# A change to a kernel

A Trainium2 kernel in raw Bass. Each change is traced through the code before it is run; then its result is given, and at the end why.

## The inputs

From the reference program:

~~~python
D_MODEL = 1024
BATCH = 1
SEQ = 512
DEPTH = 1
SB_HEADS = 8
SB_HEAD_DIM = 64
SB_WIDTH = SB_HEADS * SB_HEAD_DIM
SB_BLOCK = 128
GLA_HEADS = 4
GLA_DK = 64
GLA_DV = 128
GLA_KW = GLA_HEADS * GLA_DK
GLA_VW = GLA_HEADS * GLA_DV
GLA_RANK = 16
GLA_TAU = 16.0
GLA_CHUNK = 64
D_FF = 2816
CONV_WIDTH = 3
EPS = 1e-6
IN_SIZES = (SB_WIDTH, SB_WIDTH, SB_WIDTH,
            GLA_KW, GLA_KW, GLA_VW, GLA_VW,
            GLA_RANK,
            D_MODEL, D_MODEL)
IN_TOTAL = sum(IN_SIZES)
DEPTH_2 = 2
N_MIXERS = 2
N_A_LAYERS = (DEPTH_2 + 1) // 2
N_B_LAYERS = DEPTH_2 // 2
CHUNK = 128
GATE_WIDTH = D_MODEL
GATE_GROUPS = 8
GATE_GROUP_DIM = GATE_WIDTH // GATE_GROUPS
WINDOW_DILATIONS = ((128, 1), (512, 4), (2048, 16))
N_DIL_GROUPS = len(WINDOW_DILATIONS)
ATT_HEADS = 8
HEAD_DIM = 64
ATT_WIDTH = ATT_HEADS * HEAD_DIM
N_BUCKETS = 32
MAX_EXACT = N_BUCKETS // 2
REL_MAX_DISTANCE = max(w for w, _ in WINDOW_DILATIONS)
D_FF_2 = 4 * D_MODEL
NEG_INF = -1e30
def setup_inputs(seed=0):
    out = dict(first_inputs(seed))
    for name, value in second_inputs(seed + 1).items():
        if name != "x":
            out[name + "_2"] = value
    return out
def setup_inputs(seed=0):
    import zlib
    import numpy as np
    out = dict(_drawn_inputs(seed))
    spreads = {}
    factors = {'b_gate': 8.0,
     'b_alpha': 2.968,
     'gla_norm_g': 6.777,
     'norm_ffn_g': 3.176,
     'conv_b': 8.0,
     'a_ln_g_2': 2.889,
     'a_ln_b_2': 7.053}
    for name, (base, spread) in spreads.items():
        noise = np.random.default_rng([zlib.crc32(name.encode()), seed]).standard_normal(out[name].shape)
        drawn = base * np.exp(spread * noise) if base else spread * noise
        out[name] = __import__('jax').numpy.asarray(drawn.astype(out[name].dtype))
    for name, factor in factors.items():
        out[name] = (out[name] * factor).astype(out[name].dtype)
    return out
~~~

## The kernel

This version passes the check below. Parts that the changes do not touch are left out, as marked.

~~~python
import math
from contextlib import ExitStack
import numpy as np
import concourse.bass as bass
from concourse import mybir
F32 = mybir.dt.float32
F32R = mybir.dt.float32r
ALU = mybir.AluOpType
ACT = mybir.ActivationFunctionType
AX = mybir.AxisListType.X
P = 128
T = 512
D = 1024
KD = D // P
EPS = 1e-6
NT = T // P
FF = 2816
KF = FF // P
FF2 = 4096
SLOTS = 4
LOOK = SLOTS - 1
UT = 8
DH = 64
VG = 128
GCH = 64
TAU = 16.0
NEG = -1e30
OFF_Q, OFF_K, OFF_V = 0, 512, 1024
OFF_GQ, OFF_GK, OFF_GV, OFF_GR, OFF_GA = 1536, 1792, 2048, 2560, 3072
OFF_G0 = 3088
OFF_G1 = OFF_G0 + D
GLA_PLAN = [("q", 0), ("decay", 0), ("k", 0), ("cumulate", 0), ("va", 0), ("scale", 0), ("vb", 0), ("gate", 0),
            ("turn", 0), ("gate", 1), ("states", 0), ("gate", 2), ("q", 1), ("decay", 1), ("k", 1), ("outputs", 0),
            ("cumulate", 1), ("va", 1), ("norms", 0), ("normed", 0), ("scale", 1), ("vb", 1), ("normed", 1),
            ("gate", 3), ("turn", 1), ("gate", 4), ("states", 1), ("gate", 5), ("outputs", 1),
            ("gate", 6), ("norms", 1), ("gate", 7)]
GLA_UNITS = [e for e in GLA_PLAN if e[0] in ("q", "k", "va", "vb", "gate")]
N_GLA, N_SB = len(GLA_UNITS), 24
SB_R, SB_G, SB_Q, SB_V, SB_PAIR = 3, 4, 6, 8, 6
STREAM = [("ga", 1), ("gla", N_GLA), ("sb", N_SB), ("branch", 8), ("wout", 8), ("ffin", 2 * KF), ("ffout", 3 * KD),
          ("cgv", 8), ("cgu", 8), ("cgout", 8),
          ("up00", 16), ("down00", 16), ("up01", 16), ("down01", 16),
          ("dil", 36), ("dilout", 4),
          ("up10", 16), ("down10", 16), ("up11", 16), ("down11", 16)]
U0 = {}
NU = 0
for _name, _n in STREAM:
    U0[_name] = NU
    NU += _n
A0 = {}
NA = 0
# ... lines 52 to 54 left out
    A0[_name] = NA
    NA += _n
X_SPLITS = ["wout", "final1", "cgout", "down01", "dilout"]
SQUARES = ["start", "wout", "ffout", "final1", "cgout", "down01", "dilout", "down11"]
# ... lines 59 to 63 left out
for _name, _c in [("ogla", 4), ("osb", 4), ("y", 8), ("ffin", KF), ("v", 4), ("ug", 8), ("up00", 16), ("up01", 16),
                  ("dilo", 4), ("up10", 16), ("up11", 16)]:
    R0[_name] = _n
    _n += _c
G_MIX, G_FFN, G_FIN, G_MIX2, G_MLP2, G_FIN2, G_BG = 0, 1, 2, 3, 5, 7, 8
C_CONV = 80
C_BA = C_CONV + 4 * KF
C_GG = C_BA + 2
NP = C_GG + 4
BRANCH_BANKS = (4, 0, 1, 3)
CG_BANKS = (2, 3, 4, 5), (6, 7, 2, 3)
CO = {0: 0, 1: 512, 3: 896, 2: 1024}
CW = 1280
LOGIT = 512
DEN, NMAX, ROW = 2 * DH, 2 * DH + 2, 2 * DH + 4
TICKS = 4
STEPS = 32
DIL_UNITS = 36
LOGITS_AT, TURN_AT, SUMS_AT = {}, {}, {}
V_TURN_AT, V_SPLIT_AT = {}, {}
PERMUTE_AT, RESCALE_AT, WEIGHTS_AT = {}, {}, {}
# ... lines 85 to 101 left out
OUT_TURN_AT = {64: 0, 100: 1, 137: 2}
OUT_SPLIT_AT = {65: 0, 101: 1, 138: 2}
PART_AT = {TICKS * DIL_UNITS + _m: _m for _m in range(8)}
OUT_UNIT_AT = {150: 0, 151: 1, 152: 2}
PART_BANKS = {4: 7, 5: 3, 6: 4, 7: 5}
LAST_PARTS = (0, 1, 4, 5, 2, 6, 3, 7)
UP_BANKS = (2, 6)
LAST_TICK = TICKS * DIL_UNITS + KD + 1
HEAD_ROWS = slice(0, 64), slice(64, 128)
def step_of(n):
    return n // 8, n // 4 % 2, n % 4
def at(base, i=None, step=0):
    return base if i is None else i * step + base
class Chain:
    def __init__(self, eng, sem):
        self.eng, self.sem, self.n, self.i, self.step = eng, sem, 0, None, 0
    def __call__(self, ins):
        self.n += 1
        ins.then_inc(self.sem, 1)
        self.eng.wait_ge(self.sem, at(self.n, self.i, self.step))
    def loop(self, i, step, start=0):
        self.n -= start * step
        self.i, self.step, self.first = i, step, self.n
    def end(self, turns):
        assert self.n == self.first + self.step, (self.n - self.first, self.step)
        self.n = self.first + self.step * turns
        self.i = None
def build(nc, wst, xT, prm, cst, wup, wsT, bs, lngb, rb, onehot, fdram, out):
    es = ExitStack()
    with es:
        def sb(name, shape, dt=F32, st=es):
            return st.enter_context(nc.sbuf_tensor(name, shape, dt))
        def sem(name):
            return es.enter_context(nc.semaphore(name))
# ... lines 136 to 139 left out
        xhi = sb("xhi", [P, KD, T], F32R)
        xlo = sb("xlo", [P, KD, T], F32R)
        par = sb("par", [P, NP])
        con = sb("con", [P, 4, P])
        ident, ones = con[:, 0, :], con[:, 3, :]
        trir = sb("trir", [P, 2, P], F32R)
        rbc = sb("rbc", [P, T])
        rtmp = sb("rtmp", [P, T])
        ssum = sb("ssum", [P, T])
        sq = sb("sq", [P, 2, T])
        eps = sb("eps", [P, 1])
        rtok = sb("rtok", [P, NT])
        PS = es.enter_context(nc.psum_tensor("ps", [P, 8 * T], F32))
        def bank(b, n=1):
            return PS[:, b * T:(b + n) * T]
        with ExitStack() as m1:
            o_gla = sb("o_gla", [P, 4, T], F32, m1)
            gate_a = sb("gate_a", [P, KD, T], F32, m1)
            with ExitStack() as m:
                ga = sb("ga", [16, T], F32, m)
                wu = sb("wu", [16, 2 * P], F32, m)
                smask = sb("smask", [P, T], F32, m)
                gf = sb("gf", [P, 4, T], F32, m)
                gst = sb("gst", [P, 8, P], F32, m)
                gatt = sb("gatt", [P, 2, T], F32, m)
                gt = sb("gt", [P, 8, T], F32, m)
                gqk = sb("gqk", [P, 4, T], F32R, m)
# ... lines 167 to 206 left out
        with ExitStack() as m:
# ... lines 208 to 227 left out
            orr = [oro, orm[:, 0, :, :], orm[:, 1, :, :], dqk[:, 1, 0:2, :]]
        def gate(f):
            return gate_a[:, f, :] if f < KD else gate_b[:, f - KD, :]
        def ogla_pair(k):
            return (sqk[:, 2 * k, :], sqk[:, 2 * k + 1, :]) if k < 2 else (xhi[:, 4 + k, :], xlo[:, 4 + k, :])
        def bias_of(p):
            return (bias_a if p < 2 else bias_b)[:, 2 * (p % 2):2 * (p % 2) + 2, :]
        def part_bank(m):
            return bank(PART_BANKS.get(m, (A0["dilout"] + m) % 2))
        def out_pair(j):
            return orr[j][:, 0, :], orr[j][:, 1, :]
        def step_bank(n):
            return bank(4 + n % 2).rearrange("p (x c) -> p x c", x=2)
        def sum_halves():
            both = bank(6)[:, 0:2 * P].rearrange("p (x h d) -> p x h d", x=2, h=2)
            return both[:, :, 0, :], both[:, :, 1, :]
        def step_out(n):
            p, part, t = step_of(n)
            o = oA[:, t, p, 0:DEN] if part else oB[:, 3 - t, p, 0:DEN]
            return o.rearrange("p (x d) -> p x d", x=2)
        def first_col(n):
            return P if step_of(n)[1:] == (1, 0) else 0
        def weigh(eng, p, parts):
            return [eng.tensor_tensor(o, o, cAB[:, k, :, p, :].unsqueeze(3).to_broadcast([P, NT, 2, DH]), ALU.mult)
                    for k, o in ((k, tile[:, :, p, 0:DEN].rearrange("p t (x d) -> p t x d", d=DH)) for k, tile in parts)]
        def hl(tile, k):
            return tile[:, 0, k, :], tile[:, 1, k, :]
        s_raw = [sem("raw0_loaded"), sem("raw1_loaded")]
        s_hi = sem("unit_hi_done")
        s_split = sem("unit_split_done")
        s_unit = sem("unit_multiplied")
        s_par = sem("params_loaded")
        s_h0 = [sem(f"h{m}_loaded") for m in range(KD)]
        s_pin = sem("decay_inputs_loaded")
        s_con = sem("constants_made")
        s_free = sem("acc_bank_free")
        s_xhi = sem("x_hi_done")
        s_x = sem("x_split_done")
        s_sqd = sem("square_done")
        s_ss = sem("square_summed")
        s_nmm = sem("mean_square_multiplied")
        s_nsq = sem("rms_done")
        s_rb = sem("inverse_rms_done")
        s_rbb = sem("inverse_rms_spread")
        s_r = sem("operand_split_done")
# ... lines 273 to 331 left out
        def sbank(x, n):
            return bank((2, 3, 4, 7)[2 * x + n % 2])[:, (n // 2) * P:(n // 2 + 1) * P]
        def mm3(pe, o, w, x, first, done, **kw):
            pe.matmul(o, w[0], x[0], start=first, stop=False, **kw)
            pe.matmul(o, w[1], x[0], start=False, stop=False, **kw)
            return pe.matmul(o, w[0], x[1], start=False, stop=done, **kw)
        def mm3_heads(pe, heads, first, done=()):
            for i, (a, b) in enumerate(((0, 0), (1, 0), (0, 1))):
                for x, (o, w, v) in enumerate(heads):
                    ins = pe.matmul(o, w[a], v[b], start=first and i == 0, stop=i == 2, skip_group_check=True)
                    if i == 2 and done:
                        ins.then_inc(done[0], 1)
        @block.sync
        def _(sp):
            sp.dma_start(raw[:, 0, :], wst[0]).then_inc(s_raw[0], 16)
            sp.dma_start(raw[:, 1, :], wst[1]).then_inc(s_raw[1], 16)
            sp.wait_ge(s_split, 1)
            sp.dma_start(raw[:, 0, :], wst[2]).then_inc(s_raw[0], 16)
            with sp.Fori(0, (NU - 3) // 2, 1) as i:
                for j in range(2):
                    n = 3 + j
                    sp.wait_ge(s_split, at(n - 1, i, 2))
                    sp.dma_start(raw[:, n % 2, :], wst[2 * i + n]).then_inc(s_raw[n % 2], 16)
            for m in range(KD):
                sp.wait_ge(s_fin, m + 1)
                sp.dma_start(out[m], h[:, m, :]).then_inc(s_out, 16)
            sp.wait_ge(s_out, 16 * KD)
        @block.tensor
        def _(pe):
            def unit_ready(u, i=None, s=0):
                pe.wait_ge(s_split, at(u + 1, i, s))
            def w_tile(slot, t, n=P):
                return whi[:, slot, t * P:t * P + n], wlo[:, slot, t * P:t * P + n]
            def acc_wait(a, i=None, s=0):
                if a >= 2:
                    pe.wait_ge(s_free, at(a - 1, i, s))
            def x_tile(k):
                return xhi[:, k, :], xlo[:, k, :]
            def dense(u, a, groups, xs, i=None, us=0, as_=0, tick=None, banks=(0, 1), free=False):
                flat = [(g, t) for g, ts in enumerate(groups) for t in ts]
                for n, (g, (j, t, k)) in enumerate(flat):
                    if n == 0 or flat[n - 1][1][0] != j:
                        unit_ready(u + j, i, us)
                    first = n == 0 or flat[n - 1][0] != g
                    end = n + 1 == len(flat) or flat[n + 1][0] != g
                    if first and not free:
                        acc_wait(a + g - (len(banks) - 2), i, as_)
                    ins = mm3(pe, bank(banks[(a + g) % len(banks)]), w_tile((u + j) % SLOTS, t), xs(k), first, end)
                    if n + 1 == len(flat) or flat[n + 1][1][0] != j:
                        ins.then_inc(s_unit, 1)
                    if tick and n % 2:
                        tick(n // 2)
            def full(n_units):
                return [[(j, k, k) for k in range(UT)] for j in range(n_units)]
            def fresh(xs, made, count):
                def tile(k):
                    pe.wait_ge(made, count + k + 1)
                    return xs(k)
                return tile
            def loop(name, turns, nu, groups, xs, made, count, before=None, done=0):
                u, a, g = U0[name], A0[name], len(groups)
                assert nu % SLOTS == 0 and g % 2 == 0
                if done:
                    dense(u, a + done, groups[done:], xs, free=True)
                else:
                    dense(u, a, groups[:1], fresh(xs, made, count))
                    if before:
                        norm(before)
                    dense(u, a + 1, groups[1:], xs)
                with pe.Fori(1, turns, 1) as i:
                    dense(u, a, groups, xs, i, nu, g)
            def norm(name):
                pe.wait_ge(s_ss, S0[name] + KD)
                pe.matmul(bank(7), ones, ssum[:, :], start=True, stop=True).then_inc(s_nmm, 1)
            pe.wait_ge(s_con, 2)
            pe.wait_ge(s_par, 32)
            dense(U0["ga"], A0["ga"], full(1), fresh(x_tile, s_x, 0))
            norm("start")
            def decay(p):
                if p == 0:
                    pe.wait_ge(s_pin, 32)
                pe.wait_ge(s_gdv, 5 if p else 1)
                pe.matmul(bank(7), wu[:, p * P:(p + 1) * P], ga[:, :], start=True, stop=True).then_inc(s_gdm, 1)
            def turn(p):
                pe.wait_ge(s_free, A0["gla"] + GLA_UNITS.index(("vb", p)) + 1)
                pe.wait_ge(s_gdc, 3 * p + 3)
                if p:
# ... lines 419 to 424 left out
                for t in range(NT):
                    c = slice(t * P, (t + 1) * P)
                    mm3_heads(pe, [(bank(5 + x)[:, c], (gqk[r, 2, c], gqk[r, 3, c]), (gqk[r, 0, c], gqk[r, 1, c]))
                                   for x, r in enumerate(HEAD_ROWS)], t == 0, (s_gpe,) if t == NT - 1 else ())
            def states(p):
                pe.wait_ge(s_gdv, 1 + 8 * p + 3)
                for x in range(2):
                    for n in range(7):
                        r = slice(64 * (n % 2), 64 * (n % 2) + 64)
                        c = slice((n // 2) * P, (n // 2 + 1) * P)
                        ins = mm3(pe, sbank(x, n),
                                  (gtok[r, 0, c], gtok[r, 1, c]), (gtok[r, 2 + 2 * x, c], gtok[r, 3 + 2 * x, c]),
                                  n < 2, True, skip_group_check=True)
                    ins.then_inc(s_gpe, 1)
            def outputs(p):
                pe.wait_ge(s_gdv, 1 + 8 * p + 6)
                for x in range(2):
                    for t in range(NT):
                        c = slice(t * P, (t + 1) * P)
                        mm3(pe, bank(5 + x)[:, c], (gtok[:, 2 + 2 * x, c], gtok[:, 3 + 2 * x, c]),
                            (gatr[:, 2 * x, c], gatr[:, 2 * x + 1, c]), t == 0, True, skip_group_check=True)
                for n in range(1, 8):
                    c = slice(n * GCH, (n + 1) * GCH)
                    mm3_heads(pe, [(bank(5 + x)[:, c], (gstr[r, 0, n, :], gstr[r, 1, n, :]), (gqk[r, 0, c], gqk[r, 1, c]))
                                   for x, r in enumerate(HEAD_ROWS)], False, (s_gpe,) if n == 7 else ())
            def norms(p):
                for x in range(2):
                    pe.wait_ge(s_gdv, 1 + 8 * p + 7 + x)
                    pe.matmul(bank(2 + x), ones, gatt[:, x, :], start=True, stop=True).then_inc(s_gpe, 1)
            for what, p in GLA_PLAN:
                if (what, p) in GLA_UNITS:
                    n = GLA_UNITS.index((what, p))
                    dense(U0["gla"] + n, A0["gla"] + n, full(1), x_tile)
                elif what == "decay":
                    decay(p)
                elif what == "turn":
                    turn(p)
                elif what == "states":
                    states(p)
                elif what == "outputs":
                    outputs(p)
                elif what == "norms":
                    norms(p)
            def branch(n, count):
                if n == 1:
                    pe.wait_ge(s_free, A0["branch"])
                if n == 2:
                    pe.wait_ge(s_sac, 19)
                for j in range(n - 1, n - 1 + count):
                    dense(U0["branch"] + j, A0["branch"] + 2 * j, [[(0, 4 * m + k, k) for k in range(4)] for m in range(2)],
                          x_tile if j >= 4 else ogla_pair if j else fresh(ogla_pair, s_r, R0["ogla"]), banks=BRANCH_BANKS)
            pe.wait_ge(s_gdv, 17)
            pe.wait_ge(s_gac, 4)
            for p in range(4):
                u, a = U0["sb"] + SB_PAIR * p, A0["sb"] + SB_PAIR * p
                V, A = 8 * p, 5 * p
                def units(j, n=1):
                    dense(u + j, a + j, full(n), x_tile)
                def scores():
                    for c in (0, 1, 3, 2):
                        mm3_heads(pe, [(bank(2 + 3 * x, 3)[:, CO[c]:CO[c] + T - P * c],
                                        (sqk[r, 2, c * P:(c + 1) * P], sqk[r, 3, c * P:(c + 1) * P]),
                                        (sqk[r, 0, c * P:], sqk[r, 1, c * P:])) for x, r in enumerate(HEAD_ROWS)],
                                  c != 3, (s_spe,) if c == 2 else ())
                def tails(x):
                    z = bank(2 + 3 * x, 3)
                    for c in range(NT):
                        for d in range(c, NT):
                            o = z[:, CO[c] + P * (d - c):CO[c] + T - P * c]
                            w = trir[:, 0 if d == c else 1, :]
                            for part in range(2):
                                ins = pe.matmul(o, w, sspr[:, part, x, CO[d]:CO[d] + T - P * d], start=False,
                                                stop=True, skip_group_check=True)
                    ins.then_inc(s_spe, 1)
                def products(p=p):
                    pe.wait_ge(s_sdv, 8 * p + 7)
                    for x in range(2):
                        for c in range(NT):
                            ins = mm3(pe, bank(2)[:, c * P:], (svp[:, 0, x, c, :], svp[:, 1, x, c, :]),
                                      (sspr[:, 0, x, CO[c]:CO[c] + T - P * c], sspr[:, 1, x, CO[c]:CO[c] + T - P * c]),
                                      x == 0 and c == 0, True, skip_group_check=True)
                    ins.then_inc(s_spe, 1)
                def values_turned():
                    pe.wait_ge(s_free, a + 3)
                    for c in range(NT):
                        ins = pe.transpose(bank(5)[:, c * P:(c + 1) * P], svf[:, c * P:(c + 1) * P], ident)
                    ins.then_inc(s_spe, 1)
# ... lines 512 to 581 left out
            def bias_rows():
                pe.wait_ge(s_dld, 32)
                pe.wait_ge(s_bdv, 1)
                for g in range(4):
                    grp = max(0, g - 1)
                    ins = pe.matmul(bank(2 + g // 2)[0:8, (g % 2) * 256:(g % 2) * 256 + 256], ohs[:, 8 * grp:8 * grp + 8],
                                    ohs[:, 24 + g * 256:24 + (g + 1) * 256], start=g % 2 == 0, stop=True, skip_group_check=True)
                ins.then_inc(s_bmm, 1)
            def mlp(layer, before):
                m_t = lambda k: hl(mh, k)
                for half in range(2):
                    loop(f"up{layer}{half}", 4, 4, full(4), x_tile, s_x, X0[before], None if half else before,
                         0 if half or layer == 0 else 2)
                    if layer == 0 and half == 0:
                        bias_rows()
                    groups = [[(2 * m + k // UT, k % UT, k) for k in range(16)] for m in range(4)]
                    loop(f"down{layer}{half}", 2, 8, groups, m_t, s_r, R0[f"up{layer}{half}"])
# ... lines 599 to 618 left out
            def turned(n):
                pe.wait_ge(s_dac, n + 1)
                if n >= 2:
                    pe.wait_ge(s_dsp, n - 1)
                for x in range(2):
                    for j in range(first_col(n) // P, 2):
                        c = slice(j * P, (j + 1) * P)
                        ins = pe.transpose(step_bank(n)[:, x, c], dp[:, n % 2, x, c], ident)
                ins.then_inc(s_dtr, 1)
# ... lines 628 to 646 left out
            def v_turned(v):
                pe.wait_ge(s_free, A0["dil"] + 3 * (v + 1))
                if v:
                    pe.wait_ge(s_dvs, v)
                if v in (5, 8, 11):
                    pe.wait_ge(s_r, R0["dilo"] + v // 3)
                for t in range(NT):
                    src = dvf[:, t * P:(t + 1) * P] if v % 3 == 2 else dvf[:, t::4]
                    ins = pe.transpose(bank(7)[:, t * P:(t + 1) * P], src, ident)
                ins.then_inc(s_dtv, 1)
# ... lines 657 to 676 left out
            def outputs_turned(j, b):
                for t in range(NT):
                    ins = pe.transpose(bank(b)[:, t * P:(t + 1) * P], oA[:, t, j, 0:DEN], ident)
                ins.then_inc(s_otr, 1)
# ... lines 681 to 716 left out
            for k in range(KD):
                pe.wait_ge(s_x, X0["dilout"] + k + 1)
                for j in range(2):
                    ins = mm3(pe, bank(UP_BANKS[j]), w_tile((u + j) % SLOTS, k), x_tile(k), k == 0, k == KD - 1)
                    if k == KD - 1:
                        ins.then_inc(s_unit, 1)
            norm("dilout")
            mlp(1, "dilout")
# ... lines 725 to 737 left out
        def _(act):
            chain = Chain(act, s_ach)
            def hi(u, i=None, s=0):
                n = u + LOOK
                if n >= NU:
                    return
                act.wait_ge(s_raw[n % 2], at(16 * (n // 2 + 1), i, 8 * s))
                if n >= SLOTS:
                    act.wait_ge(s_unit, at(n - SLOTS + 1, i, s))
                act.activation(whi[:, n % SLOTS, :], raw[:, n % 2, :], ACT.Copy).then_inc(s_hi, 1)
            def x_hi(m, xn, g, sn, i=None, s=0, mi=None):
                hm = h[:, m, :]
                if sn >= 2:
                    act.wait_ge(s_ss, at(sn - 1, i, s))
                if g is not None:
                    act.activation(xhi[:, m, :], hm, ACT.Copy, scale=par[:, 8 * g + m:8 * g + m + 1] if mi is None else
                                   par[:, bass.ds(mi + 8 * g, 1)]).then_inc(s_xhi, 1)
                elif i is not None:
                    act.wait_ge(s_h0[0], 16)
                act.activation(sq[:, sn % 2, :], hm, ACT.Square).then_inc(s_sqd, 1)
            def rms(name):
                act.wait_ge(s_nmm, N0[name] + 1)
                act.activation(rtmp[:, :], bank(7), ACT.Sqrt, bias=eps[:, 0:1], scale=1.0 / D).then_inc(s_nsq, 1)
            def residual(name, turns, nu, ng, g, first=0):
                u, a, sn = U0[name], A0[name], S0[first]
                step = nu // ng if nu >= ng else 1
                with act.Fori(0, turns, 1) as i:
                    for m in range(ng):
                        for j in range(m * step, (m + 1) * step):
                            hi(u + j, i, nu)
                        act.wait_ge(s_free, at(a + m + 1, i, ng))
                        x_hi(i * ng + m, None, g, sn + m, i, ng, i * ng + m)
                rms(first)
            act.dma_start(par[:, :], prm).then_inc(s_par, 16)
            act.dma_start(con[:, :, :], cst[:, 0:4 * P].rearrange("p (a b) -> p a b", a=4)).then_inc(s_par, 16)
            for m in range(KD):
                act.dma_start(h[:, m, :], xT[m]).then_inc(s_h0[m], 16)
            act.dma_start(wu[:, :], wup).then_inc(s_pin, 16)
            act.dma_start(smask[:, :], cst[:, 4 * P:4 * P + T]).then_inc(s_pin, 16)
            act.wait_ge(s_par, 32)
            act.wait_ge(s_con, 2)
            for m in range(KD):
                act.wait_ge(s_h0[m], 16)
                x_hi(m, None, G_MIX, m)
                if m < LOOK:
                    hi(m - LOOK)
            rms("start")
            hi(0)
            for what, p in GLA_PLAN:
                if (what, p) in GLA_UNITS:
                    hi(U0["gla"] + GLA_UNITS.index((what, p)))
                elif what == "decay":
                    ba = par[:, C_BA + p:C_BA + p + 1]
                    act.wait_ge(s_gdm, p + 1)
                    if p:
                        act.wait_ge(s_gdc, 3 * p)
                    chain(act.activation(gt[:, 1, :], bank(7), ACT.Abs, bias=ba))
                    chain(act.activation(gt[:, 1, :], gt[:, 1, :], ACT.Exp, scale=-1.0))
                    act.activation(gt[:, 1, :], gt[:, 1, :], ACT.Ln, bias=1.0).then_inc(s_gad, 1)
                elif what == "cumulate":
# ... lines 798 to 801 left out
                    act.activation(gt[:, 5, :], gt[:, 2, :], ACT.Exp, scale=-1 / TAU)
                    act.activation(gt[:, 6, :], gt[:, 3, :], ACT.Exp, scale=1 / TAU).then_inc(s_gad, 1)
                elif what == "norms":
                    for x in range(2):
                        act.wait_ge(s_gpe, 11 * p + 10 + x)
                        act.activation(gatt[:, x, :], bank(2 + x), ACT.Sqrt, bias=eps[:, 0:1], scale=1.0 / VG).then_inc(s_gac, 1)
            for j in range(3):
                hi(U0["sb"] + j)
            for p in range(4):
                u = U0["sb"] + SB_PAIR * p
                V, E = 8 * p, 6 * p
                def softplus(x):
                    act.wait_ge(s_spe, E + 2 + x)
                    if p:
                        act.wait_ge(s_sdv, V - 2 + x)
                    z, t = bank(2 + 3 * x, 3)[:, 0:CW], ssp[:, x, :]
                    chain(act.activation(t, z, ACT.Abs))
                    chain(act.activation(t, t, ACT.Exp, scale=-1.0))
                    act.activation(t, t, ACT.Ln, bias=1.0).then_inc(s_sac, 1)
                def weights(x):
                    act.wait_ge(s_spe, E + 4 + x)
                    act.activation(ssp[:, x, :], bank(2 + 3 * x, 3)[:, 0:CW], ACT.Exp).then_inc(s_sac, 1)
                def gate_r():
                    act.wait_ge(s_free, A0["sb"] + SB_PAIR * p + SB_R + 1)
                    act.activation(sgr[:, 1, :], sgr[:, 0, :], ACT.Sigmoid).then_inc(s_sac, 1)
                hi(u + SB_R)
# ... lines 828 to 922 left out
            def permute(p):
                act.wait_ge(s_dof, 8 * p + 4)
                for t in range(NT):
                    act.dma_start(oP[:, t, p:p + 1, :], oB[96 - 32 * t:P - 32 * t, :, p:p + 1, :]).then_inc(s_perm, 16)
            def factors(p):
                act.wait_ge(s_min, p + 1)
                for k in (1, 2):
                    ins = act.activation(cAB[:, k, :, p, :], cAB[:, k, :, p, :], ACT.Exp)
                ins.then_inc(s_mex, 1)
# ... lines 932 to 968 left out
            for m in range(KD):
                if m == 1:
                    hi(U0["dilout"] + 3)
                act.wait_ge(s_free, A0["dilout"] + 4 + m + 1)
                x_hi(m, None, G_MLP2 + 1, S0["dilout"] + m)
            rms("dilout")
            mlp(1, None)
        @block.vector
        def _(dve):
            chain = Chain(dve, s_dch)
            def lo(u, i=None, s=0):
                n = u + LOOK
                if n >= NU:
                    return
                dve.wait_ge(s_hi, at(n + 1, i, s))
                dve.tensor_tensor(wlo[:, n % SLOTS, :], raw[:, n % 2, :], whi[:, n % SLOTS, :].bitcast(F32),
                                  ALU.subtract).then_inc(s_split, 1)
            def x_lo(m, xn, g, i=None, s=0, mi=None):
                dve.wait_ge(s_xhi, at(xn + 1, i, s))
                gain = par[:, 8 * g + m:8 * g + m + 1] if mi is None else par[:, bass.ds(mi + 8 * g, 1)]
                dve.scalar_tensor_tensor(xlo[:, m, :], h[:, m, :], gain, xhi[:, m, :].bitcast(F32), ALU.mult,
                                         ALU.subtract).then_inc(s_x, 1)
            def inverse_rms(name):
                dve.wait_ge(s_nsq, N0[name] + 1)
                dve.reciprocal(rbc[:, :], rtmp[:, :]).then_inc(s_rb, 1)
                dve.wait_ge(s_rb, N0[name] + 1)
            def split(hi_, lo_, src, sem_=None):
                chain(dve.tensor_copy(hi_, src))
                ins = dve.tensor_tensor(lo_, src, hi_.bitcast(F32), ALU.subtract)
                if sem_ is None:
                    chain(ins)
                else:
                    ins.then_inc(sem_, 1)
            def residual(name, turns, nu, ng, g):
                u, a = U0[name], A0[name]
                step = nu // ng
                with dve.Fori(0, turns, 1) as i:
                    for m in range(ng):
                        for j in range(m * step, (m + 1) * step):
                            lo(u + j, i, nu)
                        dve.wait_ge(s_unit, at(u + (m + 1) * step, i, nu))
                        hm = h[:, i * ng + m, :]
                        dve.tensor_tensor(hm, hm, bank((a + m) % 2), ALU.add).then_inc(s_free, 1)
                        if g is not None:
                            x_lo(i * ng + m, X0[name] + m, g, i, ng, i * ng + m)
            def rows(u, a, dst, mul=rbc, op0=None, i=None, us=0):
                dve.wait_ge(s_unit, at(u + 1, i, us))
                dve.tensor_tensor(dst, bank(a % 2), mul[:, :], ALU.mult).then_inc(s_free, 1)
            dve.wait_ge(s_par, 32)
            dve.tensor_copy(trir[:, :, :], con[:, 1:3, :]).then_inc(s_con, 1)
            for m in range(KD):
                x_lo(m, m, G_MIX)
                if m < LOOK:
                    lo(m - LOOK)
            inverse_rms("start")
            lo(0)
            rows(U0["ga"], A0["ga"], gt[:, 0, :])
            dve.wait_ge(s_free, 1)
            dve.tensor_copy(ga[:, :], gt[0:16, 0, :]).then_inc(s_gdv, 1)
            def normed(f):
                dve.wait_ge(s_gac, f + 1)
                o = o_gla[:, f, :]
                chain(dve.reciprocal(gatt[:, f % 2, :], gatt[:, f % 2, :]))
                dve.scalar_tensor_tensor(o, o, par[:, C_GG + f:C_GG + f + 1], gatt[:, f % 2, :], ALU.mult, ALU.mult).then_inc(s_gdn, 1)
            for what, p in GLA_PLAN:
                E = 11 * p
                if (what, p) in GLA_UNITS:
                    n = GLA_UNITS.index((what, p))
                    lo(U0["gla"] + n)
                    rows(U0["gla"] + n, A0["gla"] + n, gate(p) if what == "gate" else gf[:, ("q", "k", "va", "vb").index(what), :])
                elif what == "cumulate":
                    if p == 0:
                        dve.wait_ge(s_pin, 32)
                    ba = par[:, C_BA + p:C_BA + p + 1]
                    dve.wait_ge(s_gad, 2 * p + 1)
                    chain(dve.tensor_scalar(gt[:, 0, :], bank(7), ba, 0.0, ALU.add, ALU.min))
                    chain(dve.tensor_tensor(gt[:, 0, :], gt[:, 0, :], gt[:, 1, :], ALU.subtract))
                    cum = gt[:, 2, :]
                    dve.tensor_tensor_scan(cum, smask[:, :], gt[:, 0, :], 0.0, ALU.mult, ALU.add).then_inc(s_gdc, 1)
                    dve.wait_ge(s_gdc, 3 * p + 1)
                    c3 = cum.rearrange("p (n c) -> p n c", c=GCH)
                    lastc = c3[:, :, GCH - 1:GCH].to_broadcast([P, 8, GCH])
                    dve.tensor_tensor(gt[:, 3, :].rearrange("p (n c) -> p n c", c=GCH), lastc, c3, ALU.subtract).then_inc(s_gdc, 1)
                elif what == "scale":
                    dve.wait_ge(s_gad, 2 * p + 2)
                    dve.wait_ge(s_free, A0["gla"] + GLA_UNITS.index(("k", p)) + 1)
                    chain(dve.scalar_tensor_tensor(gt[:, 0, :], gf[:, 0, :], DH ** -0.5, gt[:, 4, :], ALU.mult, ALU.mult))
                    split(gqk[:, 0, :], gqk[:, 1, :], gt[:, 0, :])
                    chain(dve.tensor_tensor(gt[:, 1, :], gf[:, 1, :], gt[:, 5, :], ALU.mult))
                    split(gqk[:, 2, :], gqk[:, 3, :], gt[:, 1, :])
                    dve.tensor_tensor(gt[:, 7, :], gf[:, 1, :], gt[:, 6, :], ALU.mult).then_inc(s_gdc, 1)
                elif what == "turn":
                    for n in range(3):
# ... lines 1062 to 1087 left out
                elif what == "normed":
                    normed(p)
            def qk(u, a, p, which=(0, 1), ahead=True):
                for j in which:
                    if ahead:
                        lo(u + j)
                    dve.wait_ge(s_unit, u + j + 1)
                    if p:
                        dve.wait_ge(s_spe, 6 * p - 3)
                    dst = sl[:, j * T:(j + 1) * T]
                    dve.scalar_tensor_tensor(dst, bank((a + j) % 2), DH ** -0.5 if j == 0 else 1.0, rbc[:, :], ALU.mult,
                                             ALU.mult).then_inc(s_free, 1)
                    dve.wait_ge(s_free, a + j + 1)
                    split(sqk[:, 2 * j, :], sqk[:, 2 * j + 1, :], dst, s_sqk)
# ... lines 1102 to 1104 left out
            for p in range(4):
                u, a = U0["sb"] + SB_PAIR * p, A0["sb"] + SB_PAIR * p
                E, A = 6 * p, 5 * p
# ... lines 1108 to 1120 left out
                def softplus_sum(x):
                    dve.wait_ge(s_sac, A + 1 + (2 * x if p == 3 else x))
                    dve.scalar_tensor_tensor(ssp[:, x, :], bank(2 + 3 * x, 3)[:, 0:CW], 0.0, ssp[:, x, :], ALU.max,
                                             ALU.add).then_inc(s_sdv, 1)
                def softplus_split(x):
                    dve.wait_ge(s_spo, 4 * p + 1 + x)
                    split(sspr[:, 0, x, :], sspr[:, 1, x, :], ssp[:, x, :], s_sdv)
                def weights(x):
                    dve.wait_ge(s_spo, 4 * p + 3 + x)
                    split(sspr[:, 0, x, :], sspr[:, 1, x, :], ssp[:, x, :], s_sdv)
                def output(p):
                    dve.wait_ge(s_spe, 6 * p + 6)
                    dve.tensor_copy(o_sb[:, p, :], bank(2)).then_inc(s_sdv, 1)
                def gate_rows():
                    dve.wait_ge(s_sac, A + (2 if p == 3 else 3))
                    chain(dve.tensor_tensor(sgr[:, 1, :], sgr[:, 1, :], sgr[:, 0, :], ALU.mult))
                    dve.wait_ge(s_gdn, p + 1)
                    chain(dve.tensor_tensor(o_gla[:, p, :], o_gla[:, p, :], sgr[:, 1, :], ALU.mult))
# ... lines 1139 to 1257 left out
            def layer_norm(t):
                dve.wait_ge(s_cac, 8 + t + 1)
                v = vt[:, t, :]
                chain(dve.reciprocal(mv[:, t, 3:4], mv[:, t, 2:3]))
                dve.tensor_scalar(v, v, mv[:, t, 0:1], mv[:, t, 3:4], ALU.subtract, ALU.mult).then_inc(s_lnd, 1)
# ... lines 1263 to 1287 left out
                    def up_unit(m, acc, i=None):
                        lo(U0[up] + m, i, 4)
                        dve.wait_ge(s_unit, at(U0[up] + m + 1, i, 4))
                        dve.scalar_tensor_tensor(mr[:, m % 2, :], acc, 0.0, rbc[:, :], ALU.max, ALU.mult).then_inc(s_free, 1)
                        dve.wait_ge(s_ms, at(k0 + m + 1, i, 4))
                        k = m if i is None else i * 4 + m
                        split(mh[:, 0, k, :], mh[:, 1, k, :], ms[:, m % 2, :], s_r)
# ... lines 1295 to 1319 left out
            def residual_x(dn, g, name):
                residual(dn, 2, 8, 4, g)
# ... lines 1322 to 1341 left out
            def rescale(p):
                dve.wait_ge(s_perm, 64 * (p + 1))
                dve.wait_ge(s_dlg, 8 * p + 8)
                nA, nB = oA[:, :, p, NMAX:ROW], oP[:, :, p, NMAX:ROW]
                chain(dve.tensor_tensor(cAB[:, 0, :, p, :], nA, nB, ALU.min))
                chain(dve.tensor_tensor(cAB[:, 1, :, p, :], cAB[:, 0, :, p, :], nA, ALU.subtract))
                dve.tensor_tensor(cAB[:, 2, :, p, :], cAB[:, 0, :, p, :], nB, ALU.subtract).then_inc(s_min, 1)
# ... lines 1349 to 1364 left out
            def add_part(m, part):
                if part == 0:
                    dve.wait_ge(s_dop, m + 1)
                elif m != LAST_PARTS[-1]:
                    dve.wait_ge(s_dop, 4 + LAST_PARTS.index(m) + 1)
                else:
                    dve.wait_ge(s_unit, U0["dilout"] + 4)
                if part and m == 0:
                    dve.wait_ge(s_free, A0["dilout"] + 4)
                dve.tensor_tensor(h[:, m, :], h[:, m, :], part_bank(m), ALU.add).then_inc(s_free, 1)
            def outputs_split(j, b):
                dve.wait_ge(s_otr, j + 1)
                b3 = bank(b).rearrange("p (t q) -> p t q", q=P)[:, :, ::-1]
                o_hi, o_lo = (o.rearrange("p (t q) -> p t q", q=P) for o in out_pair(j))
                split(o_hi, o_lo, b3, s_r)
            def attend(tick):
# ... lines 1381 to 1395 left out
                if tick in LOGITS_AT:
# ... lines 1397 to 1405 left out
                    dve.tensor_tensor(dl[:, n % 2, :, c0:], z[:, :, c0:256], bias_of(p)[:, :, b0 + c0:b0 + 256],
                                      ALU.add).then_inc(s_dad, 1)
                    dve.wait_ge(s_dad, n + 1)
                    dve.tensor_reduce(o[:, tt, p, NMAX:ROW], dl[:, n % 2, :, c0:], AX, ALU.max, negate=True).then_inc(s_dlg, 1)
                if tick in V_SPLIT_AT:
                    v = V_SPLIT_AT[tick]
# ... lines 1412 to 1439 left out
            dve.wait_ge(s_nsq, N0["down11"] + 1)
            dve.reciprocal(rtok[:, :], rtok[:, :]).then_inc(s_rb, 1)
            dve.wait_ge(s_rbb, 1)
            for m in range(KD):
# ... lines 1444 to 1446 left out
        def _(pool):
            chain = Chain(pool, s_pch)
            def sum_squares(name, tiles=KD):
                for m in range(tiles):
                    n = S0[name] + m
                    pool.wait_ge(s_sqd, n + 1)
                    if m == 0:
                        ins = pool.tensor_copy(ssum[:, :], sq[:, 0, :])
                    else:
                        pool.wait_ge(s_ss, n)
                        ins = pool.tensor_tensor(ssum[:, :], ssum[:, :], sq[:, n % 2, :], ALU.add)
                    ins.then_inc(s_ss, 1)
            pool.memset(eps[:, :], EPS).then_inc(s_con, 1)
            sum_squares("start")
            for p in range(2):
                for x in range(2):
                    pool.wait_ge(s_gat, 2 * p + x + 1)
                    a3 = gatt[:, x, :].rearrange("p (t c) -> p t c", c=P)
                    chain(pool.affine_select(out=a3, in_=a3, pattern=[[0, NT], [1, P]], compare_op=ALU.is_ge, fill=0.0,
                                             base=0, channel_multiplier=-1))
                    pool.memset(a3[0:GCH, :, GCH:P], 0.0).then_inc(s_gpo, 1)
            pool.wait_ge(s_gdv, 17)
            pool.memset(svp[:, :, :, :, :].bitcast(F32), 0.0).then_inc(s_svz, 1)
# ... lines 1470 to 1481 left out
            for f in range(KD):
                pool.wait_ge(s_free, A0["branch"] + KD + f + 1)
                if f >= 2:
                    pool.wait_ge(s_r, R0["y"] + f - 1)
                pool.tensor_tensor(yf[:, f % 2, :], gate(f), gate(KD + f), ALU.add).then_inc(s_yad, 1)
            sum_squares("wout")
            sum_squares("ffout")
# ... lines 1489 to 1493 left out
            for t in range(NT):
                v = vt[:, t, :]
                pool.wait_ge(s_lnd, t + 1)
                chain(pool.tensor_tensor(v, v, lgb[:, 0, :], ALU.mult))
                pool.tensor_tensor(v, v, lgb[:, 1, :], ALU.add).then_inc(s_lng, 1)
            sum_squares("cgout")
            sum_squares("down01")
            for p in range(3):
# ... lines 1502 to 1504 left out
                o = oA[:, :, p, 0:DEN]
                pool.tensor_tensor(o, o, oP[:, :, p, 0:DEN], ALU.add).then_inc(s_pmr, 1)
            sum_squares("dilout")
            sum_squares("down11", KD - 1)
def bucket(distance):
    n, exact = 32, 16
    nf = np.maximum(distance, 1).astype(np.float32)
    large = exact + (np.log(nf / np.float32(exact)) / np.float32(math.log(2048 / exact)) * np.float32(n - exact)).astype(np.int32)
    return np.where(distance < exact, distance, np.minimum(large, n - 1))
def one_hot():
    col = np.arange(256)
    out = np.zeros((33, 4, 256), np.float32)
    for g in range(4):
        rel = (P if g == 0 else 0) + P - 1 - col
        ok = (rel >= 0) & (rel <= P)
        if g == 3:
            ok &= rel % 4 == 0
        row = np.where(ok, bucket(np.clip(rel, 0, P) * (1 if g < 2 else 4)), 32)
        out[row, g, col] = 1.0
    return out.reshape(33, 1024)
def constants():
    i = np.arange(P)
    keep = np.tile((np.arange(T) % GCH != 0).astype(np.float32), (P, 1))
    tri = -(i[:, None] >= i[None, :]).astype(np.float32)
    one = np.ones((P, P), np.float32)
    return np.concatenate([np.eye(P, dtype=np.float32), tri, -one, one, keep], 1)
def units(w, k_tiles=UT):
    K, M = w.shape
    n = -(-K // (P * k_tiles))
    if K < n * P * k_tiles:
        w = np.concatenate([w, np.zeros((n * P * k_tiles - K, M), w.dtype)], 0)
    return w.reshape(n, k_tiles, P, M // P, P).transpose(3, 0, 2, 1, 4).reshape(n * M // P, P, k_tiles * P)
def wide_units(w):
    return w.reshape(4, P, -1, 2, P).transpose(2, 1, 3, 0, 4).reshape(-1, P, UT * P)
# ... lines 1539 to 1554 left out
    def mlp(n):
        up, down = a["w_up_2"][n], a["w_down_2"][n]
        return [x for s in (0, FF2 // 2) for x in (units(up[:, s:s + FF2 // 2]), units(down[s:s + FF2 // 2]))]
# ... lines 1558 to 1568 left out
def columns(v):
    return v.reshape(-1, P).T
def params(a):
    g2 = a["mix_norm_g_2"], a["mlp_norm_g_2"]
    rows = [a["norm_mix_g"][0], a["norm_ffn_g"][0], a["norm_final_g"], g2[0][0], g2[0][1], g2[1][0], g2[1][1],
            a["final_norm_g_2"], a["b_gate"][0, 0], a["b_gate"][0, 1]]
    conv = np.concatenate([a["conv_w"][0], a["conv_b"]], 0).reshape(4, KF, P).transpose(2, 1, 0).reshape(P, 4 * KF)
    return np.concatenate([columns(r) for r in rows] + [conv, columns(a["b_alpha"][0]), columns(a["gla_norm_g"][0])], 1)
def kernel(**inputs):
# ... lines 1578 to 1594 left out
    args = [nc.dram_tensor(n, v.shape, mybir.dt.from_np(v.dtype), kind="ExternalInput").ap() for n, v in arrays.items()]
    fdram = nc.dram_tensor("bias_rows", (8, 1024), F32, kind="Internal").ap()
    out = nc.dram_tensor("out", (KD, P, T), F32, kind="ExternalOutput").ap()
# ... lines 1598 to 1602 left out
~~~

## The check

Each version is built for the chip and then run in the instruction-level simulator with its race detector on. The run must end, and the outputs must be finite and agree with the reference within bounds. A version can fail by a data race, a semaphore race, a deadlock, NaN or inf, wrong values, a read of memory that it has not written, or a refusal by the build. The simulator fills memory that was never written with NaN and refuses most reads of bytes that still belong to an earlier tile.

## Change 1, to the kernel above

~~~diff
--- before.py
+++ after.py
@@ -29,8 +29,8 @@
 OFF_GQ, OFF_GK, OFF_GV, OFF_GR, OFF_GA = 1536, 1792, 2048, 2560, 3072
 OFF_G0 = 3088
 OFF_G1 = OFF_G0 + D
-GLA_PLAN = [("q", 0), ("decay", 0), ("k", 0), ("cumulate", 0), ("va", 0), ("scale", 0), ("vb", 0), ("gate", 0),
-            ("turn", 0), ("gate", 1), ("states", 0), ("gate", 2), ("q", 1), ("decay", 1), ("k", 1), ("outputs", 0),
+GLA_PLAN = [("q", 0), ("k", 0), ("va", 0), ("decay", 0), ("vb", 0), ("cumulate", 0), ("gate", 0), ("scale", 0), ("gate", 1),
+            ("turn", 0), ("gate", 2), ("states", 0), ("q", 1), ("k", 1), ("decay", 1), ("outputs", 0),
             ("cumulate", 1), ("va", 1), ("norms", 0), ("normed", 0), ("scale", 1), ("vb", 1), ("normed", 1),
             ("gate", 3), ("turn", 1), ("gate", 4), ("states", 1), ("gate", 5), ("outputs", 1),
             ("gate", 6), ("norms", 1), ("gate", 7)]
@@ -70,6 +70,9 @@
 C_BA = C_CONV + 4 * KF
 C_GG = C_BA + 2
 NP = C_GG + 4
+START_BANKS = {1: 2, 2: 3}
+WARM = 14
+START_WEIGHTS = {0: 0, 1: 1, 5: 2}
 BRANCH_BANKS = (4, 0, 1, 3)
 CG_BANKS = (2, 3, 4, 5), (6, 7, 2, 3)
 CO = {0: 0, 1: 512, 3: 896, 2: 1024}
@@ -154,6 +157,8 @@
             return PS[:, b * T:(b + n) * T]
         with ExitStack() as m1:
             o_gla = sb("o_gla", [P, 4, T], F32, m1)
+            with ExitStack() as m:
+                sq8 = sb("sq8", [P, KD, T], F32, m)
             gate_a = sb("gate_a", [P, KD, T], F32, m1)
             with ExitStack() as m:
                 ga = sb("ga", [16, T], F32, m)
@@ -260,6 +265,7 @@
         s_h0 = [sem(f"h{m}_loaded") for m in range(KD)]
         s_pin = sem("decay_inputs_loaded")
         s_con = sem("constants_made")
+        s_wz = sem("warm_up_zeroed")
         s_free = sem("acc_bank_free")
         s_xhi = sem("x_hi_done")
         s_x = sem("x_split_done")
@@ -344,7 +350,10 @@
         @block.sync
         def _(sp):
             sp.dma_start(raw[:, 0, :], wst[0]).then_inc(s_raw[0], 16)
+            sp.dma_start(h[:, 1, :], xT[1]).then_inc(s_h0[1], 16)
             sp.dma_start(raw[:, 1, :], wst[1]).then_inc(s_raw[1], 16)
+            for m in (3, 5, 7):
+                sp.dma_start(h[:, m, :], xT[m]).then_inc(s_h0[m], 16)
             sp.wait_ge(s_split, 1)
             sp.dma_start(raw[:, 0, :], wst[2]).then_inc(s_raw[0], 16)
             with sp.Fori(0, (NU - 3) // 2, 1) as i:
@@ -403,10 +412,21 @@
             def norm(name):
                 pe.wait_ge(s_ss, S0[name] + KD)
                 pe.matmul(bank(7), ones, ssum[:, :], start=True, stop=True).then_inc(s_nmm, 1)
-            pe.wait_ge(s_con, 2)
-            pe.wait_ge(s_par, 32)
-            dense(U0["ga"], A0["ga"], full(1), fresh(x_tile, s_x, 0))
-            norm("start")
+            pe.wait_ge(s_wz, 1)
+            for _ in range(WARM):
+                pe.matmul(bank(7), sq[:, 0, 0:P], sq[:, 0, :], start=True, stop=True)
+            for j, k in [(0, 0), (0, 1), (1, 0), (1, 1)] + [(j, k) for k in range(2, KD) for j in range(2)]:
+                if k == 0:
+                    unit_ready(j)
+                if j == 0:
+                    pe.wait_ge(s_x, k + 1)
+                ins = mm3(pe, bank(j), w_tile(j, k), x_tile(k), k == 0, k == KD - 1)
+                if k == KD - 1:
+                    ins.then_inc(s_unit, 1)
+            def start_norm(q):
+                if q == 0:
+                    pe.wait_ge(s_par, 32)
+                    norm("start")
             def decay(p):
                 if p == 0:
                     pe.wait_ge(s_pin, 32)
@@ -454,7 +474,11 @@
             for what, p in GLA_PLAN:
                 if (what, p) in GLA_UNITS:
                     n = GLA_UNITS.index((what, p))
-                    dense(U0["gla"] + n, A0["gla"] + n, full(1), x_tile)
+                    if n in START_BANKS:
+                        dense(U0["gla"] + n, A0["gla"] + n, full(1), x_tile, tick=start_norm if n == 1 else None,
+                              banks=(START_BANKS[n],) * 2, free=True)
+                    elif n:
+                        dense(U0["gla"] + n, A0["gla"] + n, full(1), x_tile)
                 elif what == "decay":
                     decay(p)
                 elif what == "turn":
@@ -768,21 +792,26 @@
                         act.wait_ge(s_free, at(a + m + 1, i, ng))
                         x_hi(i * ng + m, None, g, sn + m, i, ng, i * ng + m)
                 rms(first)
+            act.dma_start(h[:, 0, :], xT[0]).then_inc(s_h0[0], 16)
             act.dma_start(par[:, :], prm).then_inc(s_par, 16)
+            for m in (2, 4, 6):
+                act.dma_start(h[:, m, :], xT[m]).then_inc(s_h0[m], 16)
             act.dma_start(con[:, :, :], cst[:, 0:4 * P].rearrange("p (a b) -> p a b", a=4)).then_inc(s_par, 16)
-            for m in range(KD):
-                act.dma_start(h[:, m, :], xT[m]).then_inc(s_h0[m], 16)
             act.dma_start(wu[:, :], wup).then_inc(s_pin, 16)
             act.dma_start(smask[:, :], cst[:, 4 * P:4 * P + T]).then_inc(s_pin, 16)
-            act.wait_ge(s_par, 32)
-            act.wait_ge(s_con, 2)
+            act.wait_ge(s_con, 1)
+            chain(act.activation(rtok[:, 0:1], eps[:, 0:1], ACT.Sqrt))
             for m in range(KD):
                 act.wait_ge(s_h0[m], 16)
-                x_hi(m, None, G_MIX, m)
-                if m < LOOK:
-                    hi(m - LOOK)
+                if m == 0:
+                    act.wait_ge(s_par, 16)
+                act.activation(xhi[:, m, :], h[:, m, :], ACT.Copy, scale=par[:, 8 * G_MIX + m:8 * G_MIX + m + 1]).then_inc(s_xhi, 1)
+                if m in START_WEIGHTS:
+                    hi(START_WEIGHTS[m] - LOOK)
+            for m in range(KD):
+                act.activation(sq8[:, m, :], h[:, m, :], ACT.Square).then_inc(s_sqd, 1)
+            hi(0)
             rms("start")
-            hi(0)
             for what, p in GLA_PLAN:
                 if (what, p) in GLA_UNITS:
                     hi(U0["gla"] + GLA_UNITS.index((what, p)))
@@ -1011,17 +1040,26 @@
                         dve.tensor_tensor(hm, hm, bank((a + m) % 2), ALU.add).then_inc(s_free, 1)
                         if g is not None:
                             x_lo(i * ng + m, X0[name] + m, g, i, ng, i * ng + m)
-            def rows(u, a, dst, mul=rbc, op0=None, i=None, us=0):
+            def rows(u, a, dst, i=None, us=0, b=None):
                 dve.wait_ge(s_unit, at(u + 1, i, us))
-                dve.tensor_tensor(dst, bank(a % 2), mul[:, :], ALU.mult).then_inc(s_free, 1)
+                dve.tensor_tensor(dst, bank(a % 2 if b is None else b), rbc[:, :], ALU.mult).then_inc(s_free, 1)
+            dve.memset(sq[:, :, :], 0.0).then_inc(s_wz, 1)
+            dve.wait_ge(s_par, 16)
+            for m in range(KD):
+                x_lo(m, m, G_MIX)
+                if m in START_WEIGHTS:
+                    lo(START_WEIGHTS[m] - LOOK)
+            for m in range(1, KD):
+                dve.wait_ge(s_sqd, m + 1)
+                if m == 1:
+                    dve.tensor_tensor(ssum[:, :], sq8[:, 0, :], sq8[:, 1, :], ALU.add).then_inc(s_ss, 2)
+                else:
+                    dve.wait_ge(s_ss, m)
+                    dve.tensor_tensor(ssum[:, :], ssum[:, :], sq8[:, m, :], ALU.add).then_inc(s_ss, 1)
+            lo(0)
             dve.wait_ge(s_par, 32)
             dve.tensor_copy(trir[:, :, :], con[:, 1:3, :]).then_inc(s_con, 1)
-            for m in range(KD):
-                x_lo(m, m, G_MIX)
-                if m < LOOK:
-                    lo(m - LOOK)
             inverse_rms("start")
-            lo(0)
             rows(U0["ga"], A0["ga"], gt[:, 0, :])
             dve.wait_ge(s_free, 1)
             dve.tensor_copy(ga[:, :], gt[0:16, 0, :]).then_inc(s_gdv, 1)
@@ -1035,7 +1073,8 @@
                 if (what, p) in GLA_UNITS:
                     n = GLA_UNITS.index((what, p))
                     lo(U0["gla"] + n)
-                    rows(U0["gla"] + n, A0["gla"] + n, gate(p) if what == "gate" else gf[:, ("q", "k", "va", "vb").index(what), :])
+                    dst = gate(p) if what == "gate" else gf[:, ("q", "k", "va", "vb").index(what), :]
+                    rows(U0["gla"] + n, A0["gla"] + n, dst, b=START_BANKS.get(n))
                 elif what == "cumulate":
                     if p == 0:
                         dve.wait_ge(s_pin, 32)
@@ -1457,7 +1496,6 @@
                         ins = pool.tensor_tensor(ssum[:, :], ssum[:, :], sq[:, n % 2, :], ALU.add)
                     ins.then_inc(s_ss, 1)
             pool.memset(eps[:, :], EPS).then_inc(s_con, 1)
-            sum_squares("start")
             for p in range(2):
                 for x in range(2):
                     pool.wait_ge(s_gat, 2 * p + x + 1)
~~~

### Trace

1. The diff in order.
- GLA_PLAN: pair-0 units become q, k, va, vb, gate, and decay, cumulate and scale move later.
- START_BANKS sends GLA unit 1 to bank 2 and unit 2 to bank 3. WARM=14. START_WEIGHTS maps m=0, 1, 5 to units 0, 1, 2.
- `sq8` [P,8,T] is opened and closed just before `gate_a`. There is a new semaphore `s_wz`.
- SP: loads h1, h3, h5, h7.
- PE: 14 warm matmuls into bank 7, ga and q0 interleaved in banks 0 and 1, and the norm issued from a tick inside unit k0.
- ACT: loads h0, par, h2, h4, h6, con. Waits become `s_con`≥1 and `s_par`≥16. Squares go to `sq8`.
- DVE: zeroes `sq`, does the sum of squares, and copies `trir` later. `rows` loses `mul` and `op0` and gains `b`.
- Pool: loses `sum_squares("start")`.

2. `sq8` and `gate_a` have equal size, and the stack is popped before `gate_a`, so they presumably share bytes. ACT writes `sq8`. DVE reads tile 7 last, raising `s_ss` to 8. PE's norm waits for 8, ACT's Sqrt for `s_nmm`, and DVE's `inverse_rms` for `s_nsq`. Only later does DVE write `gate(0)` with `rows`. The reuse closes on that chain, and the peak does not grow.

3. Count of `s_ss`: m=1 adds 2, giving 2. m=2 waits 2 and gives 3. m=4 waits 4 and gives 5. m=7 waits 7 and gives 8. PE waits S0["start"]+8 = 8. In "wout" Pool waits `s_sqd`≥9, since eight squares still come from "start". Its first copy makes 9 and m=1 waits 9. Pool's overwrite of `ssum` follows the PE read, because ACT passed `s_nmm` before its ninth square. Is the step of 2 legal? The Trainium skill's overview says compute semaphores go by 1. It shows no refusal of a larger step, so a small doubt about the build remains.

4. Start-up weights. m=0 converts unit 0 (raw0 at 16), m=1 unit 1 (raw1 at 16), and m=5 unit 2 (raw0 at 32, sent after `s_split`≥1). `hi(0)` converts unit 3 after SP sees `s_split`≥2. Slots 0 to 3 are all fresh, so no `s_unit` wait is needed. DVE's `lo` calls follow the same order: 0, 1, 2, then 3. No cycle appears.

5. Interleaved PE start. The order is (0,0),(0,1),(1,0),(1,1),(0,2),(1,2)…(1,7). j=0 waits `s_x`≥k+1, and j=1 uses the same k afterwards. The groups lie in banks 0 and 1, and the Trainium skill's PSUM page says `first_mm` clears only its own bank, so neither disturbs the other. `s_unit` reaches 1 after ga and 2 after q0, as DVE's `rows` calls expect.

6. New banks. Unit k0 has u=2, a=2, bank 2. va0 has a=3, bank 3. `rows(..., b=START_BANKS.get(n))` reads the same banks. vb0 has a=4, bank 0, and waits `s_free`≥3, when ga's and q0's reads are done. gate0 has a=5, bank 1, and waits 4. `turn(0)` waits A0+3+1 = 5, which covers ga, q, k, va and vb. Banks 2 and 3 have then been read before `states(0)` reuses them.

7. Bank 7. Fourteen zero matmuls read `sq` after `s_wz`≥1, so nothing unwritten is read. The norm follows on the same PE queue, and the PSUM page says matmuls complete in program order. The norm tick comes at n=1 of unit k0 with q=0. It waits `s_par`≥32, so `ones` is loaded. `decay(0)` waits `s_gdv`≥1, which follows `inverse_rms` and so the Sqrt's read of bank 7.

8. Does the norm tick deadlock? It needs eight `s_ss`, which need `sq8` squares from ACT. ACT reaches them after the `hi` calls for units 0 to 2, none of which waits on PE. DVE's sums precede `inverse_rms`. `decay(0)` is issued after va0 on PE, and its needed `s_gdv` comes from ga's rows, before any GLA row. No cycle.

9. `s_con` has two producers: Pool's memset of eps and DVE's `trir` copy. Can ACT's new `s_con`≥1 be met by the wrong one? DVE reaches `trir` only after `x_lo(0)` waits `s_xhi`≥1, and ACT issues that activation after its own `s_con` wait. Only Pool's increment can meet it, so eps is ready. `trir` is read by PE in `tails`, long after waits on later DVE instructions such as `s_gdv`≥17. The Trainium skill calls VectorE's queue strict FIFO, which supports this order.

10. `s_par` also has two producers:
`act.dma_start(par[:, :], prm).then_inc(s_par, 16)`
and, after three h loads, the `con` load with `.then_inc(s_par, 16)`. Nothing waits between them. ACT's waits on `s_con` and `s_h0[0]` come after both issues and do not wait for par. ACT then does `act.wait_ge(s_par, 16)` and reads par's gain column. DVE does `dve.wait_ge(s_par, 16)` and reads it in `x_lo`. Earlier both readers waited for 32, the sum of both loads.

11. Does the shared ACT queue make par's sixteen increments arrive first? The Trainium skill's DMA page says a DMA's increments come from up to sixteen engines that finish independently, that completion is not FIFO per issuing engine, and that two DMAs in flight on one semaphore can fill each other's counts. With both spanning 128 partitions, ten increments from par and six from con give 16 while part of par is missing. The h loads between them have their own semaphores and give no completion order. So the wait at 16 can be met by different increments.

12. Could another wait cover it? ACT's `s_h0[0]` tracks h0 only. DVE's `s_xhi` follows ACT's equally weak wait. The first `s_par`≥32 on DVE comes after all eight `x_lo`. Nothing closes it. If a schedule lands par whole first, the values are right, so this is an ordering fault and not certain wrong data.

13. Remaining places. PE no longer waits on `s_con`, and its early operands come through `s_split` and `s_x`. Scale 0 still reads `gf` before q1 rewrites it on DVE. The bodies of `turn`, further callers of `rows` and the host packing are partly left out and cannot be judged.

14. Ranking. The one unclosed fault is the `s_par`≥16 wait with par and con in flight together, met at the first activation. The increment of 2 is a lesser doubt. The forecast is a semaphore race reported on `s_par`. The chance of passing rests on the checker treating loads of one queue as completing in order.

Verdict before the run: it fails with a semaphore race (chance of passing: 30 in 100).

### Result

The version failed with a semaphore race.

~~~text
SemaphoreRace: DVE (I-10551) waits for semaphore $105 params_loaded >= 16, which can be met by Activation (I-8631) (incremented it to 16) and also by Activation (I-8635) (incremented it to 32): on hardware the wait may pass after either.
~~~

## Trying a fix

Steps 10 and 11 found this: DVE's `dve.wait_ge(s_par, 16)` may be met by I-8631 (the `par` load, to 16) or I-8635 (the `con` load, to 32). The repair gives `con` its own semaphore, keeping the early start, and moves both waits at 32.

~~~diff
--- before.py
+++ after.py
@@ -263,4 +263,5 @@
         s_unit = sem("unit_multiplied")
         s_par = sem("params_loaded")
+        s_mat = sem("matrices_loaded")
         s_h0 = [sem(f"h{m}_loaded") for m in range(KD)]
         s_pin = sem("decay_inputs_loaded")
@@ -426,5 +427,5 @@
             def start_norm(q):
                 if q == 0:
-                    pe.wait_ge(s_par, 32)
+                    pe.wait_ge(s_mat, 16)
                     norm("start")
             def decay(p):
@@ -797,5 +798,5 @@
             for m in (2, 4, 6):
                 act.dma_start(h[:, m, :], xT[m]).then_inc(s_h0[m], 16)
-            act.dma_start(con[:, :, :], cst[:, 0:4 * P].rearrange("p (a b) -> p a b", a=4)).then_inc(s_par, 16)
+            act.dma_start(con[:, :, :], cst[:, 0:4 * P].rearrange("p (a b) -> p a b", a=4)).then_inc(s_mat, 16)
             act.dma_start(wu[:, :], wup).then_inc(s_pin, 16)
             act.dma_start(smask[:, :], cst[:, 4 * P:4 * P + T]).then_inc(s_pin, 16)
@@ -1058,5 +1059,5 @@
                     dve.tensor_tensor(ssum[:, :], ssum[:, :], sq8[:, m, :], ALU.add).then_inc(s_ss, 1)
             lo(0)
-            dve.wait_ge(s_par, 32)
+            dve.wait_ge(s_mat, 16)
             dve.tensor_copy(trir[:, :, :], con[:, 1:3, :]).then_inc(s_con, 1)
             inverse_rms("start")
~~~

After the patch `s_par` counts only `par` and `s_mat` only `con`, so every wait at 16 needs one whole load. PE still waits before `ones`, DVE before copying `trir`. One more semaphore is allocated, and a left-out wait on `s_par` at 32 would now hang, though none is likely. The `sq8` reuse and the later counts trace clean; a second fault hidden by the first remains the main risk. Chance of passing: 83 in 100.

The patched version passed the check.

The run confirms the cure in the simulator; no run on a chip was made. With `s_par` raised by the `par` load alone, the waits at 16 on DVE and ACT each mean the whole load. No order beyond that is added, and the early start is kept at the price of one semaphore. The forecast's guess about left-out waits on `s_par` at 32 was borne out: nothing hung.

## Why change 1 failed

An increment that a wait did not count is safe when it is ordered after the wait, or after the increments that the wait counted. The `con` load's was ordered after neither. The Trainium skill's DMA page gives the hardware side: two loads in flight on one semaphore can fill each other's counts.

Before the change, the printed waits asked for the sum of both loads, so their order did not matter.

A chip could be harmed: by that page, ACT's start-up activation into `xhi` and DVE's `x_lo` could read gain columns before they land.

The trace in hindsight. The forecast of a semaphore race on `s_par` was right, and steps 10 to 12 decided it. One detail of step 14 is false: "met at the first activation". ACT's first activation is the Sqrt into `rtok`, which reads `eps` and precedes the `s_par` wait, and the message names a DVE wait. The result settles step 14's doubt: the checker does not take loads of one queue as completing in order. Step 3's doubt about `then_inc(s_ss, 2)` is settled for build and simulator, since the patched version keeps that line and passed. Step 2 only presumed the shared bytes, and step 13 left omitted bodies unjudged.

To carry over. When a wait counts only some of the increments that its semaphore can receive, check that each of the others is ordered after the wait or after the increments it counts. Issue of two DMA loads from one queue does not give that order. Otherwise add the order, wait for the sum, or give the uncounted increments a semaphore of their own.
